# A change to a kernel

A Trainium2 kernel in Tile for eight cores. Each change is traced through the code before it is run; then its result is given, and at the end why.

## The inputs

From the reference program:

~~~python
D_MODEL = 1024
BATCH = 1
SEQ = 512
DEPTH = 1
CTX_LEN = 256
GRID_W = 64
CONV_W = 1024
CONV_K = 31
LRU_W = 1024
LRU_HEADS = 16
LRU_HD = LRU_W // LRU_HEADS
LRU_CONV_K = 4
LRU_PAD = ((LRU_CONV_K - 1) // 2, LRU_CONV_K // 2)
LRU_C = 8.0
FFN_W = 2560
FFN_K = 3
N_MOD = 6
EPS = 1e-6
IN_W = 2 * CONV_W + 2 * LRU_W + 2 * D_MODEL
SPLIT_IN = (2 * CONV_W, 2 * CONV_W + LRU_W, 2 * CONV_W + 2 * LRU_W)
kernel_name = 'hybrid_conformer_rglru_prefix_dit'
_drawn_inputs = setup_float32
def setup_float32(seed: int = 0) -> dict:
    key = jax.random.key(0)
    ks = jax.random.split(key, 32)
    def nrm(k, shape, scale):
        return jax.random.normal(k, shape, jnp.float32) * scale
    def gain(k, shape):
        return 1.0 + 0.05 * jax.random.normal(k, shape, jnp.float32)
    u = jax.random.uniform(ks[21], (DEPTH, 2, LRU_W), jnp.float32, minval=0.9, maxval=0.999)
    a = u ** (1.0 / LRU_C)
    lam = jnp.log(a) - jnp.log1p(-a)
    return {
        'x': nrm(ks[0], (BATCH, SEQ, D_MODEL), 1.0),
        'c': nrm(ks[1], (BATCH, D_MODEL), 1.0),
        'ctx': nrm(ks[2], (BATCH, CTX_LEN, D_MODEL), 1.0),
        'c_ctx': nrm(ks[3], (D_MODEL,), 1.0),
        'w_ada': nrm(ks[4], (DEPTH, D_MODEL, N_MOD * D_MODEL), 0.5 * D_MODEL ** -0.5),
        'b_ada': nrm(ks[5], (DEPTH, N_MOD * D_MODEL), 0.02),
        'g_pre_mix': gain(ks[6], (DEPTH, D_MODEL)),
        'g_post_mix': gain(ks[7], (DEPTH, D_MODEL)),
        'g_pre_ffn': gain(ks[8], (DEPTH, D_MODEL)),
        'g_post_ffn': gain(ks[9], (DEPTH, D_MODEL)),
        'w_in': nrm(ks[10], (DEPTH, D_MODEL, IN_W), D_MODEL ** -0.5),
        'dw_conv': nrm(ks[11], (DEPTH, CONV_K, CONV_W), CONV_K ** -0.5),
        'ln_conv_g': gain(ks[12], (DEPTH, CONV_W)),
        'ln_conv_b': nrm(ks[13], (DEPTH, CONV_W), 0.02),
        'w_proj_conv': nrm(ks[14], (DEPTH, CONV_W, D_MODEL), CONV_W ** -0.5),
        'lru_conv_w': nrm(ks[15], (DEPTH, LRU_CONV_K, LRU_W), LRU_CONV_K ** -0.5),
        'lru_conv_b': nrm(ks[16], (DEPTH, LRU_W), 0.02),
        'w_rgate': nrm(ks[17], (DEPTH, 2, LRU_HEADS, LRU_HD, LRU_HD), LRU_HD ** -0.5),
        'b_rgate': nrm(ks[18], (DEPTH, 2, LRU_W), 0.02),
        'w_igate': nrm(ks[19], (DEPTH, 2, LRU_HEADS, LRU_HD, LRU_HD), LRU_HD ** -0.5),
        'b_igate': nrm(ks[20], (DEPTH, 2, LRU_W), 0.02),
        'lru_lambda': lam,
        'w_proj_lru': nrm(ks[22], (DEPTH, LRU_W, D_MODEL), LRU_W ** -0.5),
        'w_out': nrm(ks[23], (DEPTH, D_MODEL, D_MODEL), D_MODEL ** -0.5),
        'w_up': nrm(ks[24], (DEPTH, D_MODEL, 2 * FFN_W), D_MODEL ** -0.5),
        'dw_ffn': nrm(ks[25], (DEPTH, FFN_K, FFN_K, 2 * FFN_W), 1.0 / FFN_K),
        'w_down': nrm(ks[26], (DEPTH, FFN_W, D_MODEL), FFN_W ** -0.5),
    }
def setup_float32(seed=0):
    import zlib
    import numpy as np
    out = dict(_drawn_inputs(seed))
    spreads = {}
    factors = {'g_pre_mix': 3.248,
     'g_post_mix': 3.648,
     'g_pre_ffn': 2.975,
     'g_post_ffn': 3.782,
     'ln_conv_g': 24.687,
     'ln_conv_b': 59.267,
     'lru_conv_b': 2.753,
     'b_rgate': 26.615,
     'b_igate': 23.385}
    for name, (base, spread) in spreads.items():
        noise = np.random.default_rng([zlib.crc32(name.encode()), seed]).standard_normal(out[name].shape)
        drawn = base * np.exp(spread * noise) if base else spread * noise
        out[name] = __import__('jax').numpy.asarray(drawn.astype(out[name].dtype))
    for name, factor in factors.items():
        out[name] = (out[name] * factor).astype(out[name].dtype)
    return out
def setup_inputs():
    return {k: jnp.asarray(v).astype(jnp.bfloat16) for k, v in setup_float32(0).items()}
~~~

## The kernel

This version passes the check below.

~~~python
from concourse import mybir
import concourse.bass as bass
from concourse.libnrt import PhysicalAddress
from concourse.replica_groups import get_dma_mask_from_physical, logical_to_physical_core_id
BF = mybir.dt.bfloat16
F32 = mybir.dt.float32
A = mybir.AluOpType
F = mybir.ActivationFunctionType
EPS = 1e-6
CORES = ("core_a", "core_b", "hbm")
def input_shard_spec():
    return {
        "x": (None, CORES, None),
        "ctx": (None, CORES, None),
        "dw_conv": (None, None, CORES),
        "lru_conv_w": (None, None, CORES),
        "lru_conv_b": (None, CORES),
        "b_rgate": (None, None, CORES),
        "b_igate": (None, None, CORES),
        "lru_lambda": (None, None, CORES),
        "w_rgate": (None, None, CORES, None, None),
        "w_igate": (None, None, CORES, None, None),
    }
def kernel(tc, ins, outs):
    nc = tc.nc
    sp, act, dve, pool, pe = nc.sync, nc.scalar, nc.vector, nc.gpsimd, nc.tensor
    ins = {k: v[(slice(None),) * len(v.shape)] for k, v in ins.items()}
    pid = sp.partition_id()
    out = outs[0]
    w_in, w_ada, w_up, w_down = ins["w_in"][0], ins["w_ada"][0], ins["w_up"][0], ins["w_down"][0]
    def after(inst, first):
        tc.add_manual_dep(inst.ins, first.ins.name,
                          mybir.DependencyInfo(mybir.DependencyClass.Sync, mybir.DependencyReason.DATA),
                          reason="keep the DMA queues free for an exchange")
        return inst
    with tc.sbuf_pool(name="sb", bufs=1) as P, tc.sbuf_pool(name="ov", bufs=1) as OV, \
            tc.psum_pool(name="ps", bufs=2) as PS, tc.manual_schedule():
        def T(name, shape, dt=BF):
            return P.tile(shape, dt, name=name)
        def O(name, shape, off, dt=BF):
            return OV.tile(shape, dt, name=name, offset=off)
        def bank(name, dt=F32, tag="A", n=512):
            return PS.tile([128, n], dt, name=name, tag=tag, bufs={"A": 3, "B": 2, "S": 1}[tag])
        mods1 = T("mods1", [128, 8, 4], F32)
        mods2 = T("mods2", [128, 8, 4], F32)
        hfa = T("hfa", [128, 4, 8, 2, 96])
        hf = [hfa[:, i] for i in range(4)]
        uT = T("uT", [128, 8, 64])
        bT = T("bT", [128, 8, 64])
        mgT = T("mgT", [128, 8, 2, 64])
        h2f = [T(f"h2f{i}", [128, 8, 2, 64]) for i in range(4)]
        aT = [T("aT0", [128, 8, 64]), T("aT1", [128, 8, 64]), T("aT2", [64, 8, 64])]
        shared = [mods1, mods2, uT, bT, mgT, hfa] + h2f + aT
        wa1 = T("wa1", [128, 8, 256])
        wa2 = T("wa2", [128, 8, 512])
        wi = O("wi", [128, 4, 8, 128], 75264)
        wmg = O("wmg", [128, 8, 256], 83456)
        gw = T("gw", [128, 4, 128])
        wpl = O("wpl", [128, 8, 1024], 0)
        wpc = O("wpc", [128, 8, 1024], 16384)
        wo = O("wo", [128, 8, 1024], 32768)
        rowsc = T("rowsc", [16, 128])
        rowsa = T("rowsa", [56, 128])
        rowsb = T("rowsb", [24, 128])
        rows1 = T("rows1", [42, 128])
        rows3 = T("rows3", [9, 640])
        xo = T("xo", [96, 1024])
        ident = T("ident", [128, 128])
        identf = T("identf", [128, 128], F32)
        sel = T("sel", [128, 128], F32)
        onesm = T("onesm", [128, 128])
        one64 = T("one64", [128, 64])
        epst = T("epst", [128, 1], F32)
        dumm = T("dumm", [128, 1], F32)
        def kp(ap):
            return ap.rearrange("(k p) c -> p k c", p=128)
        act.dma_start(out=xo[0:64, :], in_=ins["x"][0])
        act.dma_start(out=xo[64:96, :], in_=ins["ctx"][0])
        sp.dma_start(out=rowsc[0:8, :], in_=ins["c"].rearrange("b (k p) -> (b k) p", p=128))
        sp.dma_start(out=wa1[:], in_=kp(w_ada[:, bass.ds(pid * 256, 256)]))
        def load_in(slot, col, k0=0, k1=8):
            return sp.dma_start(out=wi[:, slot, k0:k1], in_=kp(w_in[k0 * 128:k1 * 128, bass.ds(pid * 128 + col, 128)]))
        pool.memset(identf[:], 1.0)
        pool.affine_select(out=identf[:], in_=identf[:], compare_op=A.is_equal, fill=0.0, base=0,
                           pattern=[[-1, 128]], channel_multiplier=1)
        dve.memset(epst[:], EPS)
        act.activation(dumm[:], epst[:], F.Tanh)
        dve.tensor_copy(ident[:], identf[:])
        pool.dma_start(out=rowsc[8:16, :], in_=ins["c_ctx"].rearrange("(k p) -> k p", p=128))
        with tc.collective(replica_groups=[list(range(8))], shared_outs=[t[:] for t in shared], sems=20) as cc:
            def gather(i, dst, src, pat):
                cc.remote_dma_broadcast_einops(dst, src, remote_sem=cc.sems[i], repeat=pat)
                cc.wait_inc(cc.sems[i], 16, acquire=[dst])
            def alltoall(i, dst, src, pat):
                cc.remote_dma_broadcast_einops(dst, src, remote_sem=cc.sems[i], rearrange=pat)
                cc.wait_inc(cc.sems[i], 16, acquire=[dst])
            pool.dma_start(out=rowsa[0:8, :], in_=ins["g_pre_mix"].rearrange("b (k p) -> (b k) p", p=128))
            pool.dma_start(out=rowsa[8:56, :], in_=ins["b_ada"][0].rearrange("(k p) -> k p", p=128))
            pool.dma_start(out=rows1[31:35, :], in_=ins["lru_conv_w"][0])
            pool.dma_start(out=rows1[35:36, :], in_=ins["lru_conv_b"])
            pool.dma_start(out=rows1[36:38, :], in_=ins["b_rgate"][0])
            pool.dma_start(out=rows1[38:40, :], in_=ins["b_igate"][0])
            pool.dma_start(out=rows1[40:42, :], in_=ins["lru_lambda"][0])
            pool.dma_start(out=rows1[0:31, :], in_=ins["dw_conv"][0])
            sg = T("sg", [16, 128])
            srow = T("srow", [16, 128])
            sT = T("sT", [128, 16])
            act.activation(sg[:], rowsc[:], F.Tanh, scale=0.5)
            sr = dve.scalar_tensor_tensor(srow[:], sg[:], 1.0, rowsc[:], A.add, A.mult)
            after(load_in(0, 2048), sr)
            ssa = T("ssa", [96, 2], F32)
            rs = T("rs", [96, 1], F32)
            junk = T("junk", [96, 512])
            junkd = T("junkd", [96, 512])
            xn = T("xn", [96, 1024])
            dve.scalar_tensor_tensor(junk[:], xo[:, 0:512], 1.0, xo[:, 0:512], A.mult, A.mult,
                                     accum_out=ssa[:, 0:1])
            ps = bank("ps_s", BF, n=1024)
            pe.transpose(ps[:, 0:16], srow[:], ident[0:16, 0:16])
            dve.tensor_scalar(sT[:], ps[:, 0:16], 0.5, None, A.mult)
            sTv = sT[:].rearrange("p (v k) -> p v k", v=2)
            pr2 = T("pr2", [128, 56], F32)
            act.activation(dumm[:], epst[:], F.Sqrt)
            dve.scalar_tensor_tensor(junkd[:], xo[:, 512:1024], 1.0, xo[:, 512:1024], A.mult, A.mult,
                                     accum_out=ssa[:, 1:2])
            dve.tensor_tensor(rs[:], ssa[:, 0:1], ssa[:, 1:2], A.add)
            act.activation(rs[:], rs[:], F.Sqrt, bias=epst[0:96, :], scale=1.0 / 1024)
            dve.reciprocal(rs[:], rs[:])
            dve.tensor_scalar(xn[:], xo[:], rs[:], None, A.mult)
            m1s = T("m1s", [128, 4], F32)
            ps = bank("ps_m1")
            for t in range(2):
                for k in range(8):
                    pe.matmul(ps[:, 2 * t:2 * t + 2], wa1[:, k, t * 128:t * 128 + 128], sTv[:, :, k],
                              start=(k == 0), stop=(k == 7))
            m1l = act.copy(m1s[:], ps[:, 0:4])
            gather(0, mods1[:], m1s[:], "R p f -> S p R f")
            after(load_in(2, 1024), m1l)
            load_in(1, 0, 0, 4)
            ps = bank("ps_r2", BF, tag="S", n=1024)
            pe.transpose(ps[:, 0:56], rowsa[:], ident[0:56, 0:56])
            dve.tensor_copy(pr2[:], ps[:, 0:56])
            psx = [bank("ps_xl", BF, n=1024), bank("ps_xc", BF, n=1024)]
            for v, (a, n) in enumerate(((0, 64), (64, 32))):
                for k in range(8):
                    pe.transpose(psx[v][:, k * n:k * n + n], xn[a:a + n, k * 128:k * 128 + 128], ident[a:a + n, a:a + n])
            xoT = T("xoT", [128, 8, 64])
            pso = bank("ps_xo", BF, n=1024)
            for k in range(8):
                pe.transpose(pso[:, k * 64:k * 64 + 64], xo[0:64, k * 128:k * 128 + 128], ident[0:64, 0:64])
            def warm(n, tag="B"):
                ps = bank("ps_warm", tag=tag, n=1024 if tag == "B" else 512)
                for _ in range(n):
                    pe.matmul(ps[:, 0:512], ident[:], wa1[:, 0:2].rearrange("p k c -> p (k c)"), start=True, stop=True)
            warm(4)
            mv = mods1[:].rearrange("p r (t v) -> p (r t) v", v=2)
            shv = T("shv", [128, 8, 2], F32)
            gsc = T("gsc", [128, 8, 2], F32)
            def both(ap):
                return ap.unsqueeze(2).broadcast_to([128, 8, 2])
            dve.scalar_tensor_tensor(gsc[:], mv[:, 8:16], 1.0, both(pr2[:, 16:24]), A.add, A.add)
            dve.tensor_tensor(gsc[:], gsc[:], both(pr2[:, 0:8]), A.mult)
            dve.tensor_tensor(shv[:], mv[:, 0:8], both(pr2[:, 8:16]), A.add)
            hown = [T(f"hown{i}", [128, 2, 96]) for i in range(4)]
            for i in range(4):
                for k in (2 * i, 2 * i + 1):
                    act.activation(hown[i][:, k % 2, 64:96], psx[1][:, k * 32:k * 32 + 32], F.Identity,
                                   scale=gsc[:, k, 1:2], bias=shv[:, k, 1:2])
                    hl = dve.tensor_scalar(hown[i][:, k % 2, 0:64], psx[0][:, k * 64:k * 64 + 64],
                                           gsc[:, k, 0:1], shv[:, k, 0:1], A.mult, A.add)
                gather((1, 2, 16, 17)[i], hf[i].rearrange("p r k t -> p r (k t)"),
                       hown[i][:].rearrange("p k t -> p (k t)"), "R p f -> S p R f")
            dve.memset(gw[:], 0.0)
            lnr = T("lnr", [128, 1024])
            dve.memset(lnr[:], 0.0)
            pr1 = T("pr1", [128, 42], F32)
            ps = bank("ps_r1", BF, tag="S", n=1024)
            pe.transpose(ps[:, 0:42], rows1[:], ident[0:42, 0:42])
            dve.tensor_copy(pr1[:], ps[:, 0:42])
            hw = T("hw", [128, 31], F32)
            dve.tensor_scalar(hw[:], pr1[:, 0:31], 0.5, None, A.mult)
            dconv = T("dconv", [128, 29, 128])
            idb = ident[:].unsqueeze(1)
            for d0, d1, src in ((25, 29, pr1[:, 31:35]), (0, 25, hw[:, 6:31])):
                pool.tensor_tensor(dconv[:, d0:d1, :], idb.broadcast_to([128, d1 - d0, 128]),
                                   src.unsqueeze(2).broadcast_to([128, d1 - d0, 128]), A.mult)
            for h in range(2):
                dve.tensor_tensor(sel[:, h * 64:h * 64 + 64], identf[:, 0:64], identf[:, 64:128], A.add)
            dve.tensor_scalar(sel[:], sel[:], 1.0 / 1024, None, A.mult)
            dve.memset(onesm[:], 1.0 / 1024)
            dve.memset(one64[:], 1.0)
            mrow = T("mrow", [128, 64])
            dve.memset(mrow[:], 0.0)
            dve.memset(mrow[0:2, :], 0.5)
            xrl = T("xrl", [128, 515])
            xrc = T("xrc", [128, 259])
            vsp = T("vsp", [128, 542])
            for t, n in ((xrl, 512), (xrc, 256)):
                dve.memset(t[:, 0:1], 0.0)
                dve.memset(t[:, n + 1:n + 3], 0.0)
            dve.memset(vsp[:, 0:15], 0.0)
            dve.memset(vsp[:, 527:542], 0.0)
            for h in range(2):
                for g, nm in enumerate(("w_rgate", "w_igate")):
                    d = sp.dma_start(out=gw[h * 64:h * 64 + 64, 2 * g:2 * g + 2, h * 64:h * 64 + 64],
                                     in_=ins[nm][0, :, h].rearrange("d i j -> i d j"))
                    if h == g == 0:
                        after(d, hl)
            load_in(1, 0, 4, 8)
            load_in(3, 3072)
            sp.dma_start(out=lnr[0:1, :], in_=ins["ln_conv_g"])
            sp.dma_start(out=lnr[1:2, :], in_=ins["ln_conv_b"])
            for r0, nm in ((0, "g_pre_ffn"), (8, "g_post_mix"), (16, "g_post_ffn")):
                sp.dma_start(out=rowsb[r0:r0 + 8, :], in_=ins[nm].rearrange("b (k p) -> (b k) p", p=128))
            sp.dma_start(out=wmg[:], in_=kp(w_in[:, bass.ds(pid * 256 + 4096, 256)]))
            def load_sq(dst, name, k0, k1):
                return sp.dma_start(out=dst[:, k0:k1], in_=kp(ins[name][0, k0 * 128:k1 * 128]))
            for (a, b) in ((0, 4), (4, 8)):
                load_sq(wpl, "w_proj_lru", a, b)
            dwf = ins["dw_ffn"][0].rearrange("a b c -> (a b) c")
            sp.dma_start(out=rows3[:, 0:256], in_=dwf[:, bass.ds(pid * 320 + 64, 256)])
            sp.dma_start(out=rows3[:, 256:320], in_=dwf[:, bass.ds(pid * 320, 64)])
            sp.dma_start(out=rows3[:, 320:640], in_=dwf[:, bass.ds(pid * 320 + 2560, 320)])
            load_sq(wpc, "w_proj_conv", 0, 4)
            sp.dma_start(out=wa2[:], in_=kp(w_ada[:, bass.ds(pid * 512 + 2048, 512)]))
            warm(4)
            dve.tensor_copy(xoT[:].rearrange("p k t -> p (k t)"), pso[:, 0:512])
            sp8 = T("sp8", [128, 2], F32)
            p4 = T("p4", [128, 2], F32)
            n4 = T("n4", [128, 2], F32)
            hb = T("hb", [128, 4], F32)
            act.activation(sp8[:], pr1[:, 40:42], F.Softplus, scale=-1.0)
            dve.tensor_scalar(p4[:], sp8[:], 4.0, None, A.mult)
            dve.tensor_scalar(n4[:], sp8[:], -4.0, None, A.mult)
            dve.tensor_scalar(hb[:], pr1[:, 36:40], 0.5, None, A.mult)
            act.activation(dumm[:], epst[:], F.Exp)
            def hlat(k):
                return hf[k // 2][:, :, k % 2, 0:64]
            def proj(ps_ap, w_of_k, rhs_of_k):
                for k in range(8):
                    pe.matmul(ps_ap, w_of_k(k), rhs_of_k(k), start=(k == 0), stop=(k == 7))
            xf = T("xf", [128, 1024])
            sgg = T("sgg", [128, 512])
            def hctx(k):
                return hf[k // 2][:, :, k % 2, 64:96]
            psr, psg, psv = bank("ps_xrl"), bank("ps_g"), bank("ps_v")
            psrc = bank("ps_xrc", tag="B", n=1024)
            def part(ps_ap, slot, rhs, i):
                for k in (2 * i, 2 * i + 1):
                    pe.matmul(ps_ap, wi[:, slot, k, :], rhs(k), start=(k == 0), stop=(k == 7))
            for i in range(4):
                part(psrc[:, 0:256], 0, hctx, i)
                part(psr[:], 0, hlat, i)
                if i < 3:
                    part(psg[:], 2, hlat, i)
            xcf = T("xcf", [128, 256], F32)
            act.copy(xrc[:, 1:257], psrc[:, 0:256])
            act.copy(xrl[:, 1:513], psr[:])
            act.activation(xcf[:], psrc[:, 0:256], F.Identity, scale=pr1[:, 32:33], bias=pr1[:, 35:36])
            part(psg[:], 2, hlat, 3)
            for j, o in ((0, (xcf[:],)), (2, (xcf[:],)), (3, (xf[:, 0:256], xf[:, 768:1024]))):
                for d in o:
                    dve.scalar_tensor_tensor(d, xrc[:, j:j + 256], pr1[:, 31 + j:32 + j], xcf[:], A.mult, A.add)
            ps = bank("ps_cl", tag="B", n=1024)
            for j in range(4):
                pe.matmul(ps[:, 0:512], dconv[:, 25 + j, :], xrl[:, j:j + 512], start=(j == 0), stop=(j == 3))
            act.activation(xf[:, 256:768], ps[:, 0:512], F.Identity, bias=pr1[:, 35:36])
            act.activation(sgg[:], psg[:], F.Tanh, scale=0.5)
            rr = [O(f"rr{d}", [128, 768], 49152 + d * 3072, F32) for d in range(2)]
            aa = [O(f"aa{d}", [128, 768], 55296 + d * 3072, F32) for d in range(2)]
            th = [O(f"th{d}", [128, 768], 61440 + d * 1536) for d in range(2)]
            e2 = [T(f"e2{d}", [128, 768], BF) for d in range(2)]
            ww = [O(f"ww{d}", [128, 768], 64512 + d * 1536) for d in range(2)]
            ii = [O(f"ii{d}", [128, 768], 67584 + d * 1536) for d in range(2)]
            hh = [O(f"hh{d}", [128, 768], 70656 + d * 1536) for d in range(2)]
            def gate(d, g, dst):
                pg = bank(f"ps_g{d}{g}", tag="B", n=1024)
                w = gw[:, 2 * g + d, :]
                if d == 0:
                    pe.matmul(pg[:, 512:1024], w, xf[:, 256:768], start=True, stop=True)
                    pe.matmul(pg[:, 256:512], w, xf[:, 0:256], start=True, stop=True)
                    src = pg[:, 256:1024]
                else:
                    pe.matmul(pg[:, 0:512], w, xf[:, 256:768], start=True, stop=True)
                    pe.matmul(pg[:, 512:768], w, xf[:, 768:1024], start=True, stop=True)
                    src = pg[:, 0:768]
                act.activation(dst[:], src, F.Tanh, scale=0.5, bias=hb[:, 2 * g + d:2 * g + d + 1])
            proj(psv[:], lambda k: wi[:, 1, k, :], hlat)
            dve.scalar_tensor_tensor(vsp[:, 15:527], sgg[:], 1.0, psv[:], A.add, A.mult)
            xv = [xf[:, 0:768], xf[:, 256:1024]]
            us = T("us", [128, 512])
            psc = bank("ps_conv")
            cpart = T("cpart", [128, 512], F32)
            def dtaps(a, b):
                for j in range(a, b):
                    if j == 0:
                        dve.tensor_scalar(cpart[:], vsp[:, 0:512], hw[:, 0:1], None, A.mult)
                    else:
                        dve.scalar_tensor_tensor(cpart[:], vsp[:, j:j + 512], hw[:, j:j + 1], cpart[:], A.mult, A.add)
            dtaps(0, 2)
            def taps(a, b):
                for j in range(a, b):
                    pe.matmul(psc[:], dconv[:, j - 6, :], vsp[:, j:j + 512], start=(j == 6), stop=(j == 30))
            for d in range(2):
                gate(d, 0, rr[d])
                if d == 0:
                    gate(d, 1, ii[d])
                    taps(6, 10)
                else:
                    taps(10, 13)
                    gate(d, 1, ii[d])
                    taps(13, 22)
                    pr3 = T("pr3", [128, 24], F32)
                    ps3 = bank("ps_r3", BF, tag="S", n=1024)
                    pe.transpose(ps3[:, 0:24], rowsb[:], ident[0:24, 0:24])
                    gb5 = T("gb5", [128, 8], F32)
                    ps5 = bank("ps_g5")
                    for k in range(8):
                        pe.matmul(ps5[:, k:k + 1], lnr[:, k * 128:k * 128 + 128], ident[:, 0:1], start=True, stop=True)
                    taps(22, 31)
                act.activation(aa[d][:], rr[d][:], F.Exp, scale=n4[:, d:d + 1], bias=n4[:, d:d + 1])
                pool.tensor_tensor(e2[d][:], aa[d][:], aa[d][:], A.mult)
                act.activation(th[d][:], rr[d][:], F.Tanh, scale=p4[:, d:d + 1], bias=p4[:, d:d + 1])
                dve.scalar_tensor_tensor(ii[d][:], ii[d][:], 1.0, xv[d], A.add, A.mult)
                dtaps(2 + 2 * d, 4 + 2 * d)
                dve.scalar_tensor_tensor(ww[d][:], e2[d][:], 1.0, th[d][:], A.add, A.mult)
                if d == 1:
                    dve.tensor_copy(pr3[:], ps3[:, 0:24])
                    dve.tensor_scalar(gb5[:], ps5[:, 0:8], 0.5, None, A.mult)
                    ucp = dve.tensor_tensor(us[:], cpart[:], psc[:], A.add)
                    alltoall(3, uT[:], us[:].rearrange("p (s t) -> p s t", s=8), "R p S t -> S p R t")
            dg5 = O("dg5", [128, 8, 128], 87552)
            pool.tensor_tensor(dg5[:], idb.broadcast_to([128, 8, 128]),
                               gb5[:].unsqueeze(2).broadcast_to([128, 8, 128]), A.mult)
            act.activation(dumm[:], epst[:], F.Sqrt)
            for d in range(2):
                act.activation(ww[d][:], ww[d][:], F.Sqrt, scale=0.25)
            after(load_sq(wpc, "w_proj_conv", 4, 8), ucp)
            def load_wo(a, b):
                return sp.dma_start(out=wo[:, :, a:b], in_=kp(ins["w_out"][0][:, a:b]))
            load_wo(0, 512)
            load_wo(512, 768)
            psgt = bank("ps_gt")
            proj(psgt[:], lambda k: wi[:, 3, k, :], hlat)
            gl = T("gl", [128, 512])
            sq = T("sq", [128, 512])
            act.activation(sq[:], uT[:].rearrange("p k t -> p (k t)"), F.Square)
            act.activation(gl[:], psgt[:], F.Gelu_apprx_tanh)
            act.activation(dumm[:], epst[:], F.Sqrt)
            def scan(d, first):
                if first:
                    dve.tensor_tensor(ii[d][:], ii[d][:], ww[d][:], A.mult)
                elif d == 0:
                    dve.tensor_tensor_scan(hh[d][:], aa[d][:], ii[d][:], 0.0, A.mult, A.add)
                else:
                    dve.tensor_tensor_scan(hh[d][:, ::-1], aa[d][:, ::-1], ii[d][:, ::-1], 0.0, A.mult, A.add)
            scan(0, True)
            scan(0, False)
            scan(1, True)
            def bc_t(ap):
                return ap.unsqueeze(2).broadcast_to([128, ap.shape[1], 64])
            def bc_k(ap, n=8):
                return ap.unsqueeze(1).broadcast_to([128, n, 64])
            mgs = T("mgs", [128, 8, 2, 64])
            psm = [bank(f"ps_mg{t}") for t in range(2)]
            def mgate(t, a, b):
                for k in range(a, b):
                    pe.matmul(psm[t][:], wmg[:, k, t * 128:t * 128 + 128], hlat(k), start=(k == 0), stop=(k == 7))
            mgate(0, 0, 3)
            psl = bank("ps_ln", tag="S")
            for k in range(8):
                pe.matmul(psl[:, 0:64], onesm[:], uT[:, k, :], start=(k == 0), stop=(k == 7))
            for k in range(8):
                pe.matmul(psl[:, 64:128], onesm[:], sq[:, k * 64:k * 64 + 64], start=(k == 0), stop=(k == 7))
            mgate(0, 3, 8)
            mgate(1, 0, 2)
            mu = T("mu", [128, 64], F32)
            var = T("var", [128, 64], F32)
            std = T("std", [128, 64], F32)
            rstd = T("rstd", [128, 64])
            dve.tensor_copy(mu[:], psl[:, 0:64])
            dve.tensor_tensor(var[:], mu[:], mu[:], A.mult)
            dve.tensor_tensor(var[:], psl[:, 64:128], var[:], A.subtract)
            dve.tensor_scalar(var[:], var[:], 0.0, None, A.max)
            act.activation(std[:], var[:], F.Sqrt, bias=epst[:])
            act.activation(dumm[:], epst[:], F.Tanh)
            ug = T("ug", [128, 8, 64])
            lth = T("lth", [128, 8, 64])
            ca = T("ca", [128, 8, 64])
            with nc.allow_low_precision(reason="a normaliser rounded once"):
                dve.reciprocal(rstd[:], std[:])
            dve.tensor_tensor(ug[:], uT[:], bc_k(rstd[:]), A.mult)
            mrl = dve.scalar_tensor_tensor(mrow[0:1, :], mu[0:1, :], -0.5, rstd[0:1, :], A.mult, A.mult)
            scan(1, False)
            psw = [bank(f"ps_w{i}", tag="B", n=1024) for i in range(2)]
            for k in range(8):
                o = psw[k // 4][:, k % 4 * 64:k % 4 * 64 + 64]
                pe.matmul(o, dg5[:, k, :], ug[:, k, :], start=True, stop=False)
                pe.matmul(o, lnr[:, k * 128:k * 128 + 128], mrow[:], start=False, stop=True)
            mgate(1, 2, 8)
            m2s = T("m2s", [128, 4], F32)
            ps = bank("ps_m2", tag="S")
            for t in range(4):
                for k in range(8):
                    pe.matmul(ps[:, t:t + 1], wa2[:, k, t * 128:t * 128 + 128], sTv[:, 0:1, k],
                              start=(k == 0), stop=(k == 7))
            for i in range(2):
                s, w = slice(4 * i, 4 * i + 4), psw[i][:, 0:256].rearrange("p (k t) -> p k t", k=4)
                act.activation(lth[:, s], w, F.Tanh)
                dve.scalar_tensor_tensor(ca[:, s], lth[:, s], 1.0, w, A.add, A.mult)
            bs = T("bs", [128, 512])
            dve.tensor_tensor(bs[:], hh[0][:, 256:768], hh[1][:, 0:512], A.add)
            bm = dve.tensor_tensor(bs[:], bs[:], gl[:], A.mult)
            alltoall(4, bT[:], bs[:].rearrange("p (s t) -> p s t", s=8), "R p S t -> S p R t")
            for t in range(2):
                mgl = act.activation(mgs[:, :, t, :], psm[t][:].rearrange("p (s t) -> p s t", s=8), F.Tanh, scale=0.5)
            act.copy(m2s[:], ps[:, 0:4])
            gather(6, mods2[:], m2s[:], "R p f -> S p R f")
            alltoall(5, mgT[:].rearrange("p r a t -> p r (a t)"), mgs[:].rearrange("p s a t -> p s (a t)"), "R p S t -> S p R t")
            act.activation(dumm[:], epst[:], F.Sqrt)
            after(load_wo(768, 1024), bm)
            tga = mgT[:, 0:4].rearrange("p r a t -> p (r a) t")
            tgb = mgT[:, 4:8].rearrange("p r a t -> p (r a) t")
            def square(ps_ap, w, src, js=range(8), ks=range(8)):
                for k in ks:
                    for n, j in enumerate(js):
                        pe.matmul(ps_ap[:, n * 64:n * 64 + 64], w[:, k, j * 128:j * 128 + 128], src[:, k, :],
                                  start=(k == 0 and n == 0), stop=(k == 7 and n == len(js) - 1))
            m2v = mods2[:].rearrange("p r t -> p (r t)")
            gg1 = T("gg1", [128, 8], F32)
            gsc2 = T("gsc2", [128, 8], F32)
            sh2 = T("sh2", [128, 8])
            gg2 = T("gg2", [128, 8])
            dve.tensor_tensor(gg1[:], m2v[:, 0:8], pr2[:, 24:32], A.add)
            dve.scalar_tensor_tensor(gg1[:], gg1[:], 0.5, pr3[:, 8:16], A.mult, A.mult)
            dve.scalar_tensor_tensor(gsc2[:], m2v[:, 16:24], 1.0, pr2[:, 40:48], A.add, A.add)
            dve.tensor_tensor(gsc2[:], gsc2[:], pr3[:, 0:8], A.mult)
            dve.tensor_tensor(sh2[:], m2v[:, 8:16], pr2[:, 32:40], A.add)
            dve.tensor_tensor(gg2[:], m2v[:, 24:32], pr2[:, 48:56], A.add)
            dve.tensor_tensor(gg2[:], gg2[:], pr3[:, 16:24], A.mult)
            def di(t):
                return {4: 0, 0: 9, 1: 18}[t]
            prf = T("prf", [128, 5, 9], F32)
            ps = bank("ps_rf", BF, tag="S", n=1024)
            for t in range(5):
                pe.transpose(ps[:, t * 16:t * 16 + 9], rows3[:, t * 128:t * 128 + 128], ident[0:9, 0:9])
            dve.tensor_copy(prf[:], ps[:, 0:80].rearrange("p (t j) -> p t j", t=5)[:, :, 0:9])
            dff = O("dff", [128, 27, 128], 75264)
            zp = [O(f"zp{t}", [128, 10, 66], 59392 + t * 1344) for t in range(4)] + [T("zp4", [128, 10, 66])]
            for t in (2, 3, 4, 0, 1):
                pool.memset(zp[t][:], 0.0)
            for t in (4, 0, 1):
                pool.tensor_tensor(dff[:, di(t):di(t) + 9, :], idb.broadcast_to([128, 9, 128]),
                                   prf[:, t].unsqueeze(2).broadcast_to([128, 9, 128]), A.mult)
            dg = O("dg", [128, 8, 128], 87552)
            pool.tensor_tensor(dg[:], idb.broadcast_to([128, 8, 128]), gg2[:].unsqueeze(2).broadcast_to([128, 8, 128]), A.mult)
            psa = bank("ps_ya")
            square(psa, wpc, ca)
            ma = T("ma", [128, 8, 64])
            dve.scalar_tensor_tensor(ma[:], tga, 1.0, psa[:].rearrange("p (k t) -> p k t", k=8), A.add, A.mult)
            mm = T("mm", [128, 8, 64])
            for i, (a, b) in enumerate(((0, 4), (4, 8))):
                s = slice(a, b)
                psb = bank(f"ps_yb{i}")
                square(psb, wpl, bT, range(a, b))
                dve.scalar_tensor_tensor(mm[:, s], tgb[:, s], 1.0,
                                         psb[:, 0:(b - a) * 64].rearrange("p (k t) -> p k t", k=b - a), A.add, A.mult)
                dve.tensor_tensor(mm[:, s], mm[:, s], ma[:, s], A.add)
            psy = [bank("ps_y0"), bank("ps_y1")]
            for i in range(2):
                for q in range(2):
                    square(psy[q], wo, mm, range(4 * q, 4 * q + 4), range(4 * i, 4 * i + 4))
            onepart = [slice(0, 4), slice(4, 8)]
            def rstd_of(name, sqt, scale):
                p = bank(name + "_p", tag="S")
                for k in range(8):
                    pe.matmul(p[:, 0:64], onesm[:], sqt[:, k, :], start=(k == 0), stop=(k == 7))
                s = T(name + "_s", [128, 64], F32)
                r = T(name + "_r", [128, 64])
                act.activation(s[:], p[:, 0:64], F.Sqrt, bias=epst[:], scale=scale)
                with nc.allow_low_precision(reason="a normaliser rounded once"):
                    dve.reciprocal(r[:], s[:])
                return r
            warm(2)
            sqy = T("sqy", [128, 8, 64])
            yg = T("yg", [128, 8, 64])
            for i, s in enumerate(onepart):
                w = psy[i][:, 0:256].rearrange("p (k t) -> p k t", k=4)
                act.activation(sqy[:, s], w, F.Square)
                dve.tensor_tensor(yg[:, s], w, bc_t(gg1[:, s]), A.mult)
            r1 = rstd_of("ry", sqy, 0.25)
            warm(8)
            x1 = T("x1", [128, 8, 64])
            sqx = T("sqx", [128, 8, 64])
            for s in onepart:
                dve.tensor_tensor(yg[:, s], yg[:, s], bc_k(r1[:], 4), A.mult)
            for s in onepart:
                dve.tensor_tensor(x1[:, s], yg[:, s], xoT[:, s], A.add)
            act.activation(sqx[:, 0:4], x1[:, 0:4], F.Square)
            dve.tensor_tensor(sqx[:, 4:8], x1[:, 4:8], x1[:, 4:8], A.mult)
            x1g = T("x1g", [128, 8, 64])
            dve.tensor_tensor(x1g[:], x1[:], bc_t(gsc2[:]), A.mult)
            r2 = rstd_of("rx", sqx, 1.0)
            h2 = [T(f"h2{i}", [128, 2, 64]) for i in range(4)]
            for i in range(4):
                s = slice(2 * i, 2 * i + 2)
                dve.tensor_tensor(h2[i][:], x1g[:, s], bc_k(r2[:], 2), A.mult)
                h2l = dve.tensor_tensor(h2[i][:], h2[i][:], bc_t(sh2[:, s]), A.add)
                gather((7, 8, 18, 19)[i], h2f[i][:].rearrange("p r k t -> p r (k t)"), h2[i][:].rearrange("p k t -> p (k t)"), "R p f -> S p R f")
            wu = O("wu", [128, 8, 640], 49152)
            after(sp.dma_start(out=wu[:, :, 256:320], in_=kp(w_up[:, bass.ds(pid * 320, 64)])), mgl)
            sp.dma_start(out=wu[:, :, 320:640], in_=kp(w_up[:, bass.ds(pid * 320 + 2560, 320)]))
            sp.dma_start(out=wu[:, :, 0:256], in_=kp(w_up[:, bass.ds(pid * 320 + 64, 256)]))
            wd = [O("wd0", [128, 8, 1024], 32768), O("wd1", [128, 8, 1024], 16384), O("wd2", [128, 4, 1024], 0)]
            wdv = w_down.rearrange("(r c) d -> c r d", c=320)
            wd2v = w_down.rearrange("(r p c) d -> p c r d", p=2, c=320)
            for p in range(2):
                sp.dma_start(out=wd[2][p * 64:p * 64 + 64], in_=wd2v[p, 0:64])
            def load_wd(t, r):
                c = 64 + 128 * t
                return sp.dma_start(out=wd[t][:, r:r + 4], in_=wdv[c:c + 128, r:r + 4])
            after(load_wd(1, 0), h2l)
            load_wd(1, 4)
            load_wd(0, 0)
            load_wd(0, 4)
            act.activation(dumm[:], epst[:], F.Silu)
            x1t = O("x1t", [128, 512], 83456, F32)
            gt2 = O("gt2", [128, 512], 85504)
            pg = bank("ps_gt2", tag="B", n=1024)
            for k in range(8):
                h, j = k // 4, k % 4
                pe.matmul(pg[h * 64:h * 64 + 64, j * 128:j * 128 + 128], one64[:], dg[:, k, :], start=True, stop=True)
            px = bank("ps_x1t", BF, tag="B", n=2048)
            for k in range(8):
                h, j = k // 4, k % 4
                pe.transpose(px[h * 64:h * 64 + 64, j * 128:j * 128 + 128], x1[:, k, :], ident[:])
            act.copy(gt2[:], pg[:, 0:512])
            dve.tensor_copy(x1t[:], px[:, 0:512])
            warm(6, "A")
            def up_part(t, p, i):
                for k in (2 * i, 2 * i + 1):
                    pe.matmul(p[:], wu[:, k, t * 128:t * 128 + 128], h2f[i][:, :, k % 2, :], start=(k == 0), stop=(k == 7))
            def up_copy(t, p):
                act.copy(zp[t][:, 1:9, 1:65], p[:].rearrange("p (r c) -> p r c", r=8))
            def up(t):
                p = bank(f"ps_z{t}")
                for i in range(4):
                    up_part(t, p, i)
                up_copy(t, p)
            def tap(t, j):
                return zp[t][:, j // 3:j // 3 + 8, j % 3:j % 3 + 64]
            def conv(t):
                p = bank(f"ps_c{t}")
                a = 3 if t == 1 else 0
                for j in range(a, 9):
                    pe.matmul(p[:], dff[:, di(t) + j, :], tap(t, j), start=(j == a), stop=(j == 8))
                return p
            def grid(ap):
                return ap.rearrange("p (r c) -> p r c", r=8)
            pr9 = O("pr9", [128, 9, 512], 66048)
            cg = T("cg", [128, 1024])
            def products(js):
                for j in js:
                    act.activation(grid(pr9[:, j, :]), tap(3, j), F.Copy, scale=prf[:, 3, j:j + 1])
            q9 = pr9[:].rearrange("p j n -> p (j n)")
            part1 = T("part1", [128, 512], F32)
            sm1 = T("sm1", [128, 512])
            def tapped(dst, t, j):
                if j == 0:
                    dve.tensor_scalar(grid(dst[:]), tap(t, j), prf[:, t, j:j + 1], None, A.mult)
                else:
                    dve.scalar_tensor_tensor(grid(dst[:]), tap(t, j), prf[:, t, j:j + 1], grid(dst[:]), A.mult, A.add)
            sl = [T("sl0", [128, 512]), T("sl1", [128, 512]), T("sl2", [64, 512])]
            at = [T("at0", [128, 512]), T("at1", [128, 512]), T("at2", [64, 512])]
            def send(t):
                alltoall(9 + t, aT[t][:], at[t][:].rearrange("p (s t) -> p s t", s=8), "R p S t -> S p R t")
            a2 = T("a2", [128, 512], F32)
            pz = [bank("ps_z2"), bank("ps_z3")]
            for t, i in ((2, 0), (3, 0), (2, 1), (3, 1), (2, 2), (2, 3), (3, 2), (3, 3)):
                up_part(t, pz[t - 2], i)
                if i == 3:
                    up_copy(t, pz[t - 2])
            for j in range(7):
                tapped(a2, 2, j)
            products(range(0, 4))
            pool.tensor_tensor(cg[:], q9[:, 0:1024], q9[:, 1024:2048], A.add)
            up(4)
            products(range(4, 5))
            up(1)
            products(range(5, 8))
            pool.tensor_tensor(q9[:, 0:1024], q9[:, 2048:3072], q9[:, 3072:4096], A.add)
            pc4 = conv(4)
            act.activation(sl[1][:], pc4[:], F.Silu)
            products(range(8, 9))
            for d, t, j in ((part1, 1, 0), (a2, 2, 7), (part1, 1, 1), (a2, 2, 8), (part1, 1, 2)):
                tapped(d, t, j)
            act.activation(sl[2][:], a2[64:128, :], F.Silu)
            a2l = dve.tensor_tensor(at[2][:], a2[0:64, :], sl[2][:], A.mult)
            send(2)
            up(0)
            pc1 = conv(1)
            dve.tensor_tensor(sm1[:], part1[:], pc1[:], A.add)
            dve.tensor_tensor(at[1][:], sm1[:], sl[1][:], A.mult)
            send(1)
            dve.tensor_tensor(cg[:], cg[:], q9[:, 0:1024], A.add)
            dve.tensor_tensor(cg[:, 0:512], cg[:, 0:512], cg[:, 512:1024], A.add)
            dve.tensor_tensor(cg[:, 0:512], cg[:, 0:512], q9[:, 4096:4608], A.add)
            act.activation(sl[0][:], cg[:, 0:512], F.Silu)
            aP2 = T("aP2", [128, 4, 64])
            pairs = aT[2][:].rearrange("c (r p) t -> c p r t", p=2)
            pool.tensor_copy(aP2[0:64], pairs[:, 0])
            sp.dma_start(out=aP2[64:128], in_=pairs[:, 1])
            pc = conv(0)
            dve.tensor_tensor(at[0][:], pc[:], sl[0][:], A.mult)
            send(0)
            act.activation(dumm[:], epst[:], F.Sqrt)
            psf = [bank(f"ps_f{q}") for q in range(2)]
            def down(q, n, t):
                lhs = aP2 if t == 2 else aT[t]
                m = lhs.shape[1]
                for r in range(m):
                    for h in range(2):
                        c = h * 512 + q * 256
                        pe.matmul(psf[q][h * 64:h * 64 + 64, 0:256], lhs[:, r, :], wd[t][:, r, c:c + 256],
                                  start=(n == 0 and r == 0), stop=(n == 2 and r == m - 1))
            for q in range(2):
                down(q, 0, 2)
            for q in range(2):
                down(q, 1, 1)
            jf = T("jf", [128, 256])
            s = [T(f"rf_s{q}", [128, 1], F32) for q in range(2)]
            r3 = T("rf_r", [128, 1], F32)
            fg = [T(f"fg{q}", [128, 256], F32) for q in range(2)]
            ob = [T(f"ob{q}", [128, 256]) for q in range(2)]
            p = bank("rf_p", tag="S")
            for q in range(2):
                c = slice(q * 256, q * 256 + 256)
                down(q, 2, 0)
                act.activation(jf[:], psf[q][:, 0:256], F.Square, accum_out=s[q][:])
                dve.tensor_tensor(fg[q][:], psf[q][:, 0:256], gt2[:, c], A.mult)
            for q in range(2):
                pe.matmul(p[:, 0:1], sel[:], s[q][:], start=(q == 0), stop=(q == 1))
            act.activation(r3[:], p[:, 0:1], F.Sqrt, bias=epst[:])
            dve.reciprocal(r3[:], r3[:])
            for q in range(2):
                c = slice(q * 256, q * 256 + 256)
                dve.scalar_tensor_tensor(ob[q][:], fg[q][:], r3[:], x1t[:, c], A.mult, A.add)
            fin = hfa[:].rearrange("p i r k t -> p (i r k t)")[:, 0:4096].rearrange("p (q r c) -> p q r c", q=2, r=8)
            for arm in tc.SwitchCoreId([mybir.EngineType.Pool]):
                me = arm.logical % 8
                root = PhysicalAddress.from_phys(logical_to_physical_core_id(arm.logical - me, arm.node_id_4),
                                                 node_id=arm.node_id_4)
                for q, h in ((0, 0), (0, 1), (1, 0), (1, 1)):
                    p = slice(h * 64, h * 64 + 64)
                    cc.remote_dma(fin[p, q, me], ob[q][p], remote_sem=cc.sems[12 + 2 * q + h], pid=root.pnc, routing_id=root.rid,
                                  dma_engine_mask=get_dma_mask_from_physical(arm.pa.phys, root.phys))
                if me == 0:
                    masks = [get_dma_mask_from_physical(logical_to_physical_core_id(c, arm.node_id_4), root.phys)
                             for c in range(arm.logical, arm.logical + 8)]
                    for q, h in ((0, 0), (0, 1), (1, 0), (1, 1)):
                        cc.wait_inc(cc.sems[12 + 2 * q + h], sum(bin(m).count("1") for m in masks),
                                    acquire=[fin[h * 64:h * 64 + 64, q]])
            ov = out[0].rearrange("(r t) c -> t r c", t=64)
            for q in range(2):
                for h, e in ((0, sp), (1, act)):
                    c = h * 512 + q * 256
                    e.dma_start(out=ov[:, :, c:c + 256], in_=fin[h * 64:h * 64 + 64, q])
~~~

## The check

Each version is built for the chip and then run in the instruction-level simulator with its race detector on. The run must end, and the outputs must be finite and agree with the reference within bounds. A version can fail by a data race, a semaphore race, a deadlock, NaN or inf, wrong values, a read of memory that it has not written, or a refusal by the build. The simulator fills memory that was never written with NaN and refuses most reads of bytes that still belong to an earlier tile. Tile gives a tile its slot at its first write; tiles of one tag take their slots in the order in which the code first writes them, while other ready work may be reordered; a deadlock over slots is found when the kernel is built. The race detector takes semaphore waits and drains, with what follows from them, as order. Queue order serves between TensorE's matmuls and transposes, except in the row-tile case below; on another engine it does not order a compute instruction's write after an earlier compute instruction's read, whatever the distance. It also counts as data races, when nothing orders them, two engines on one PSUM bank and 32-partition quadrant, reads included; two matmuls from different row tiles of one tiling mode into one bank and quadrant; and two Pool instructions in which different Q7 cores both read or both write the same 16 partitions, the cores being counted from each operand's start partition. A wait on an engine's compute instruction covers its earlier compute instructions. Most reads of SBUF or PSUM bytes last written under another tensor's name are refused, padding included.

## Change 1, to the kernel above

~~~diff
--- before.py
+++ after.py
@@ -136,7 +136,6 @@
             m1l = act.copy(m1s[:], ps[:, 0:4])
             gather(0, mods1[:], m1s[:], "R p f -> S p R f")
             after(load_in(2, 1024), m1l)
-            load_in(1, 0, 0, 4)
             ps = bank("ps_r2", BF, tag="S", n=1024)
             pe.transpose(ps[:, 0:56], rowsa[:], ident[0:56, 0:56])
             dve.tensor_copy(pr2[:], ps[:, 0:56])
@@ -206,7 +205,7 @@
                                      in_=ins[nm][0, :, h].rearrange("d i j -> i d j"))
                     if h == g == 0:
                         after(d, hl)
-            load_in(1, 0, 4, 8)
+            load_in(1, 0)
             load_in(3, 3072)
             sp.dma_start(out=lnr[0:1, :], in_=ins["ln_conv_g"])
             sp.dma_start(out=lnr[1:2, :], in_=ins["ln_conv_b"])
@@ -222,8 +221,8 @@
             sp.dma_start(out=rows3[:, 256:320], in_=dwf[:, bass.ds(pid * 320, 64)])
             sp.dma_start(out=rows3[:, 320:640], in_=dwf[:, bass.ds(pid * 320 + 2560, 320)])
             load_sq(wpc, "w_proj_conv", 0, 4)
-            sp.dma_start(out=wa2[:], in_=kp(w_ada[:, bass.ds(pid * 512 + 2048, 512)]))
-            warm(4)
+            sp.dma_start(out=wa2[:, 0:6], in_=kp(w_ada[0:768, bass.ds(pid * 512 + 2048, 512)]))
+            warm(3)
             dve.tensor_copy(xoT[:].rearrange("p k t -> p (k t)"), pso[:, 0:512])
             sp8 = T("sp8", [128, 2], F32)
             p4 = T("p4", [128, 2], F32)
@@ -323,30 +322,35 @@
                 act.activation(th[d][:], rr[d][:], F.Tanh, scale=p4[:, d:d + 1], bias=p4[:, d:d + 1])
                 dve.scalar_tensor_tensor(ii[d][:], ii[d][:], 1.0, xv[d], A.add, A.mult)
                 dtaps(2 + 2 * d, 4 + 2 * d)
-                dve.scalar_tensor_tensor(ww[d][:], e2[d][:], 1.0, th[d][:], A.add, A.mult)
-                if d == 1:
+                if d == 0:
+                    dve.scalar_tensor_tensor(ww[d][:], e2[d][:], 1.0, th[d][:], A.add, A.mult)
+                else:
                     dve.tensor_copy(pr3[:], ps3[:, 0:24])
                     dve.tensor_scalar(gb5[:], ps5[:, 0:8], 0.5, None, A.mult)
                     ucp = dve.tensor_tensor(us[:], cpart[:], psc[:], A.add)
                     alltoall(3, uT[:], us[:].rearrange("p (s t) -> p s t", s=8), "R p S t -> S p R t")
+                    dve.scalar_tensor_tensor(ww[d][:], e2[d][:], 1.0, th[d][:], A.add, A.mult)
             dg5 = O("dg5", [128, 8, 128], 87552)
             pool.tensor_tensor(dg5[:], idb.broadcast_to([128, 8, 128]),
                                gb5[:].unsqueeze(2).broadcast_to([128, 8, 128]), A.mult)
             act.activation(dumm[:], epst[:], F.Sqrt)
             for d in range(2):
                 act.activation(ww[d][:], ww[d][:], F.Sqrt, scale=0.25)
-            after(load_sq(wpc, "w_proj_conv", 4, 8), ucp)
+            after(sp.dma_start(out=wa2[:, 6:8], in_=kp(w_ada[768:1024, bass.ds(pid * 512 + 2048, 512)])), ucp)
+            load_sq(wpc, "w_proj_conv", 4, 8)
             def load_wo(a, b):
                 return sp.dma_start(out=wo[:, :, a:b], in_=kp(ins["w_out"][0][:, a:b]))
             load_wo(0, 512)
             load_wo(512, 768)
+            prf = T("prf", [128, 5, 9], F32)
+            psrf = bank("ps_rf", BF, tag="S", n=1024)
+            for t in range(5):
+                pe.transpose(psrf[:, t * 16:t * 16 + 9], rows3[:, t * 128:t * 128 + 128], ident[0:9, 0:9])
             psgt = bank("ps_gt")
             proj(psgt[:], lambda k: wi[:, 3, k, :], hlat)
             gl = T("gl", [128, 512])
             sq = T("sq", [128, 512])
             act.activation(sq[:], uT[:].rearrange("p k t -> p (k t)"), F.Square)
-            act.activation(gl[:], psgt[:], F.Gelu_apprx_tanh)
-            act.activation(dumm[:], epst[:], F.Sqrt)
             def scan(d, first):
                 if first:
                     dve.tensor_tensor(ii[d][:], ii[d][:], ww[d][:], A.mult)
@@ -354,9 +358,9 @@
                     dve.tensor_tensor_scan(hh[d][:], aa[d][:], ii[d][:], 0.0, A.mult, A.add)
                 else:
                     dve.tensor_tensor_scan(hh[d][:, ::-1], aa[d][:, ::-1], ii[d][:, ::-1], 0.0, A.mult, A.add)
+            dve.tensor_copy(prf[:], psrf[:, 0:80].rearrange("p (t j) -> p t j", t=5)[:, :, 0:9])
             scan(0, True)
             scan(0, False)
-            scan(1, True)
             def bc_t(ap):
                 return ap.unsqueeze(2).broadcast_to([128, ap.shape[1], 64])
             def bc_k(ap, n=8):
@@ -373,6 +377,12 @@
             for k in range(8):
                 pe.matmul(psl[:, 64:128], onesm[:], sq[:, k * 64:k * 64 + 64], start=(k == 0), stop=(k == 7))
             mgate(0, 3, 8)
+            m2s = T("m2s", [128, 4], F32)
+            psm2 = bank("ps_m2", tag="B", n=1024)
+            for t in range(4):
+                for k in range(8):
+                    pe.matmul(psm2[:, t:t + 1], wa2[:, k, t * 128:t * 128 + 128], sTv[:, 0:1, k],
+                              start=(k == 0), stop=(k == 7))
             mgate(1, 0, 2)
             mu = T("mu", [128, 64], F32)
             var = T("var", [128, 64], F32)
@@ -382,8 +392,11 @@
             dve.tensor_tensor(var[:], mu[:], mu[:], A.mult)
             dve.tensor_tensor(var[:], psl[:, 64:128], var[:], A.subtract)
             dve.tensor_scalar(var[:], var[:], 0.0, None, A.max)
+            scan(1, True)
             act.activation(std[:], var[:], F.Sqrt, bias=epst[:])
-            act.activation(dumm[:], epst[:], F.Tanh)
+            act.activation(gl[:], psgt[:], F.Gelu_apprx_tanh)
+            act.copy(m2s[:], psm2[:, 0:4])
+            gather(6, mods2[:], m2s[:], "R p f -> S p R f")
             ug = T("ug", [128, 8, 64])
             lth = T("lth", [128, 8, 64])
             ca = T("ca", [128, 8, 64])
@@ -398,12 +411,6 @@
                 pe.matmul(o, dg5[:, k, :], ug[:, k, :], start=True, stop=False)
                 pe.matmul(o, lnr[:, k * 128:k * 128 + 128], mrow[:], start=False, stop=True)
             mgate(1, 2, 8)
-            m2s = T("m2s", [128, 4], F32)
-            ps = bank("ps_m2", tag="S")
-            for t in range(4):
-                for k in range(8):
-                    pe.matmul(ps[:, t:t + 1], wa2[:, k, t * 128:t * 128 + 128], sTv[:, 0:1, k],
-                              start=(k == 0), stop=(k == 7))
             for i in range(2):
                 s, w = slice(4 * i, 4 * i + 4), psw[i][:, 0:256].rearrange("p (k t) -> p k t", k=4)
                 act.activation(lth[:, s], w, F.Tanh)
@@ -414,8 +421,6 @@
             alltoall(4, bT[:], bs[:].rearrange("p (s t) -> p s t", s=8), "R p S t -> S p R t")
             for t in range(2):
                 mgl = act.activation(mgs[:, :, t, :], psm[t][:].rearrange("p (s t) -> p s t", s=8), F.Tanh, scale=0.5)
-            act.copy(m2s[:], ps[:, 0:4])
-            gather(6, mods2[:], m2s[:], "R p f -> S p R f")
             alltoall(5, mgT[:].rearrange("p r a t -> p r (a t)"), mgs[:].rearrange("p s a t -> p s (a t)"), "R p S t -> S p R t")
             act.activation(dumm[:], epst[:], F.Sqrt)
             after(load_wo(768, 1024), bm)
@@ -440,11 +445,6 @@
             dve.tensor_tensor(gg2[:], gg2[:], pr3[:, 16:24], A.mult)
             def di(t):
                 return {4: 0, 0: 9, 1: 18}[t]
-            prf = T("prf", [128, 5, 9], F32)
-            ps = bank("ps_rf", BF, tag="S", n=1024)
-            for t in range(5):
-                pe.transpose(ps[:, t * 16:t * 16 + 9], rows3[:, t * 128:t * 128 + 128], ident[0:9, 0:9])
-            dve.tensor_copy(prf[:], ps[:, 0:80].rearrange("p (t j) -> p t j", t=5)[:, :, 0:9])
             dff = O("dff", [128, 27, 128], 75264)
             zp = [O(f"zp{t}", [128, 10, 66], 59392 + t * 1344) for t in range(4)] + [T("zp4", [128, 10, 66])]
             for t in (2, 3, 4, 0, 1):
@@ -598,14 +598,14 @@
             a2l = dve.tensor_tensor(at[2][:], a2[0:64, :], sl[2][:], A.mult)
             send(2)
             up(0)
+            dve.tensor_tensor(cg[:], cg[:], q9[:, 0:1024], A.add)
+            dve.tensor_tensor(cg[:, 0:512], cg[:, 0:512], cg[:, 512:1024], A.add)
+            dve.tensor_tensor(cg[:, 0:512], cg[:, 0:512], q9[:, 4096:4608], A.add)
+            act.activation(sl[0][:], cg[:, 0:512], F.Silu)
             pc1 = conv(1)
             dve.tensor_tensor(sm1[:], part1[:], pc1[:], A.add)
             dve.tensor_tensor(at[1][:], sm1[:], sl[1][:], A.mult)
             send(1)
-            dve.tensor_tensor(cg[:], cg[:], q9[:, 0:1024], A.add)
-            dve.tensor_tensor(cg[:, 0:512], cg[:, 0:512], cg[:, 512:1024], A.add)
-            dve.tensor_tensor(cg[:, 0:512], cg[:, 0:512], q9[:, 4096:4608], A.add)
-            act.activation(sl[0][:], cg[:, 0:512], F.Silu)
             aP2 = T("aP2", [128, 4, 64])
             pairs = aT[2][:].rearrange("c (r p) t -> c p r t", p=2)
             pool.tensor_copy(aP2[0:64], pairs[:, 0])
~~~

### Trace

1. The hunks, in order.
 - `load_in(1, 0, 0, 4)` is dropped and `load_in(1, 0, 4, 8)` becomes `load_in(1, 0)`: `wi` slot 1, SP queue.
 - The `wa2` load is cut to k 0:6, and `warm(4)` becomes `warm(3)` (tag B).
 - For d = 1, the `ww[1]` product moves behind `ucp` and `alltoall(3, ...)`.
 - `wa2[:, 6:8]` is loaded after `ucp`, and `wpc` 4:8 follows it on SP.
 - The `prf` transposes move up (`psrf`, tag S), with their DVE copy before `scan(0, True)`.
 - Gelu moves behind `std`, and `scan(1, True)` behind the variance. Two dummy activations go.
 - `m2s` and its matmuls move up, from tag S to tag B (`psm2`). `gather(6)` now precedes exchanges 4 and 5.
 - The `cg` sums and the `sl[0]` Silu move ahead of `conv(1)`.

2. Is all of `wi` slot 1 written before it is read? `load_in(1, 0)` has k0=0, k1=8, hence rows 0:1024 and `wi[:, 1, 0:8]`. The only reader is `proj(psv[:], lambda k: wi[:, 1, k, :], hlat)`, later in code. The column is `pid * 128 + 0`, as in both old halves. Every byte is covered, under the name `wi`.

3. Is `wa2` complete? The first piece is rows 0:768, so `kp` gives 128 x 6 x 512 into `wa2[:, 0:6]`. The second is rows 768:1024, two blocks into `wa2[:, 6:8]`. Both use columns `pid * 512 + 2048`. The pieces are disjoint, and the `psm2` matmuls over k = 0..7 come after both, with Tile's dependency on each. `kp` and `pid` were defined far earlier.

4. Can the late piece hang? SP waits for `ucp`, a DVE add of `cpart` and `psc`. `psc` comes from PE taps on `vsp`, `dconv`; none needs `wa2` 6:8. SP loads issued earlier include everything `ucp` needs: `wi`, `gw`, `lnr`, `rowsb`. No cycle forms. `wpc` 4:8 sits behind it on SP and is first read by `square(psa, wpc, ca)`, later.

5. The `ww[1]` move. It reads `e2[1]` (Pool) and `th[1]` (ACT), both written earlier in code. Pool's `e2[1]` multiply stands before exchange 3 on Pool, so even a Pool blocked in the exchange has already issued it. The exchange waits on `us`, written by DVE before `ww[1]`. The ACT Sqrt of `ww[1]` follows in code. Its dependency is the same RAW edge as before.

6. Tag S holds one slot. The new order is `ps_r3`, `ps_rf`, `ps_ln`, `ry_p`, `rx_p`, `rf_p`. `ps_rf` is first written by PE after `ps_r3` is freed by `dve.tensor_copy(pr3[:], ps3[:, 0:24])`, which precedes `ucp` on DVE. `ps_ln` needs the `prf` copy, which DVE issues before the scans and which waits only on the five transposes. Those read `rows3`, loaded by three SP transfers (columns 0:256, 256:320, 320:640) ahead of `wpc` 0:4. The slot passes on without a loop.

7. Are the `prf` operands sound? Transposes of [9, 128] write columns t*16 to t*16+8. The copy views 80 columns as 5 x 16 and takes 0:9, so nothing unwritten is read. The nine-element rows are stepped 16 bf16, starting on 32-byte boundaries. The odd last element zeroes only its half-word partner, column 9, per the Trainium skill's PSUM page, which nothing reads. `prf` is read by `dff` and `tapped` later, under the same name.

8. Tag B has two slots, each of two banks. Previous users are `ps_g00`, `ps_g01`, `ps_g10`, `ps_g11`, all freed by ACT Tanh reads. Next come `psm2`, `psw0`, `psw1`. `psm2` takes one slot and `psw0` the other; `psw1` must wait until `psm2` is freed by `act.copy(m2s[:], psm2[:, 0:4])`. That copy is behind `std` and Gelu on ACT. `std` needs `var`, hence `psl`, whose matmuls precede `psm2` on PE. Gelu needs `psgt`, earlier still. PE's own order is psgt, mgate, psl, mgate, psm2, mgate, psw: the awaited copy never needs `psw1`. Does an ACT instruction ahead of the copy read `psw`? No; the `lth` Tanh comes after it. This could have been a deadlock and is not.

9. Accumulation in `psm2`: four columns in one bank, each with `start` at k=0 and `stop` at k=7, finished before the next column starts. The Trainium skill says that `first_mm` clears bits over the bank and not data, so finished columns stay. The copy on ACT waits for the last matmul; PE then writes `psm[1]`, in a tag A bank, and `psw0`, in the other B slot. `psw1` waits for the copy. No two engines meet on a bank.

10. Tag A: `psgt`, `ps_mg0`, `ps_mg1` fill three slots. Gelu frees `psgt` later than before. Next to ask for a slot is `ps_ya`, behind `psw` on PE. Gelu depends on nothing past `psl`, so the slot returns. `ps_mg0` and `ps_mg1` reuse the slots of `psc` and `ps_g5`, freed by `ucp` and `gb5`.

11. DVE order now: prf copy, scan 0, mu/var, `scan(1, True)`, reciprocal, `ug`, `mrl`, `scan(1, False)`. `scan(1, True)` needs the Sqrt of `ww[1]`, which ACT issues before `sq` and `std`. `scan(1, False)` follows its input. `bs` multiplies by `gl`, written by the moved Gelu before it in code. Removing `dumm` activations removes only table preloads; the skill says a compiler pass puts a load before each activation that needs one.

12. Exchange 6 moves ahead of 4; it already stood ahead of 5. `cc.sems[6]` is used once, as are `cc.sems[4]` and `cc.sems[5]`, so no wait can be met by another exchange. All cores run the same order. `m2s` depends on exchange 3 through `std`, and on nothing from 4 or 5; `dg5` on Pool comes before it. `mods2` has no reader before `gg1`, so remote writes arriving early overwrite nothing in use.

13. Overlays: `zp0`/`zp1` span 59392 to 62080, over `aa1` (58368 to 61440) and `th0`. `zp3` runs to 64768, over `ww0` from 64512. Are these still live at the Pool memsets? Last readers are `scan(1, False)`, the two `ww` products and `scan(0, True)`, all DVE instructions earlier in code and independent of those memsets. `dff` at 75264 lies over `wi`, whose last reader is `psgt`.

14. The `cg` block. It reads `q9[:, 0:1024]` (Pool, issued before `send(2)`) and `q9[:, 4096:4608]` (`products(range(8, 9))`, ACT). DVE then takes `sm1`, which needs `pc1`. `conv(1)` needs `zp[1]`, written before, plus an A slot: `pc4` and `ps_z0` are freed by ACT's `sl[1]` Silu and `up_copy(0, ...)`, both ahead of the `sl[0]` Silu. `at[1]` uses `sl[1]`, already written. No edge points backwards.

15. No new tile adds SBUF, and PSUM stays 3 + 4 + 1 = 8 banks. The riskiest new access is the `psw1` write into the `psm2` slot, closed by `act.copy(m2s[:], psm2[:, 0:4])` standing before every `psw` reader on ACT. The forecast is a pass.

Verdict before the run: it passes the check (chance of passing: 90 in 100).

### Result

The version passed the check.

## Why change 1 passed

A near version deadlocked:

~~~text
concourse.bass_interp.DeadlockException: Deadlock detected!
Tile ps_ln_519 (needed by I-520, InstMatmult from kernel.py::375) is waiting for a slot of tag 'S' of pool 'ps' (bufs=1); all of that tag's slots are held by ps_rf_493.
If the tiles on a line above must be live at the same time, raise bufs= for their tag or give some of them another tag.
Core 0, ins I-521, InstMatmult from kernel.py::375 deadlocked waiting for instruction I-520, InstMatmult from kernel.py::375 to start in instruction I-521
Core 0, ins I-522, InstMatmult from kernel.py::375 deadlocked waiting for instruction I-521, InstMatmult from kernel.py::375 to start in instruction I-522
[cut]
~~~

From that version to this one:

~~~diff
--- before.py
+++ after.py
@@ -359,4 +359,5 @@
                 else:
                     dve.tensor_tensor_scan(hh[d][:, ::-1], aa[d][:, ::-1], ii[d][:, ::-1], 0.0, A.mult, A.add)
+            dve.tensor_copy(prf[:], psrf[:, 0:80].rearrange("p (t j) -> p t j", t=5)[:, :, 0:9])
             scan(0, True)
             scan(0, False)
@@ -415,5 +416,4 @@
                 act.activation(lth[:, s], w, F.Tanh)
                 dve.scalar_tensor_tensor(ca[:, s], lth[:, s], 1.0, w, A.add, A.mult)
-            dve.tensor_copy(prf[:], psrf[:, 0:80].rearrange("p (t j) -> p t j", t=5)[:, :, 0:9])
             bs = T("bs", [128, 512])
             dve.tensor_tensor(bs[:], hh[0][:, 256:768], hh[1][:, 0:512], A.add)
~~~

The place most likely to break is PSUM tag S, which has one slot. The change moves `ps_rf` ahead of `ps_ln`, so the first `psl` matmul cannot start until DVE reads `psrf`. Here `dve.tensor_copy(prf[:], psrf[...])` stands before `scan(0, True)`. On DVE's in-order queue it therefore precedes `dve.tensor_copy(mu[:], psl[:, 0:64])`, and it needs only the five transposes. The slot frees, the `psl` matmuls run, then `mu` reads them.

The near version had that copy after the `lth`/`ca` loop, behind the `mu` copy on the same queue. The `mu` copy waited for the `psl` matmuls, and those waited for the slot that only the later `prf` copy could free. The message names this: `ps_ln_519`, needed by I-520, waits for tag 'S' (bufs=1), all held by `ps_rf_493`. The DVE half of the cycle is read from the code, since the printed message is cut.

The deciding rule comes from the code and the message: a one-slot tag passes on only after its holder's last access, here a read, so under `tc.manual_schedule()`, which keeps each engine's written order, that reader must not queue behind a reader of the next tile. DVE's strict FIFO queue is on a skill page.

On a chip. No chip run of this version is shown, and a pass in the simulator leaves that open.

The trace in hindsight. Step 6 decided it: the `prf` copy that frees the slot for `ps_ln` is one "which DVE issues before the scans". That is the very placement in which the near version differs.

Step 4 is false where it says "SP loads issued earlier include everything `ucp` needs". `cpart` uses `hw`, made from `rows1`, which Pool's queue loads, and `xo` comes from ACT's queue. These do not wait for `wa2[:, 6:8]`, so its conclusion stands.

Recounted and sound: tag B's `psm2`/`psw1` order (step 8), the zp overlays (step 13) and 3 + 4 + 1 = 8 banks (step 15). The pass settles, for the simulator only, the doubt over gather 6's earlier place; the doubt over a deadlock in the B slots was settled when the kernel was built.

To carry over. When a tile of a one-slot PSUM tag is moved ahead of another, check that the engine reading the first does so, in its own queue, before any instruction that needs the second.
